# A change to a kernel

A Trainium2 kernel in raw Bass. Each change is traced through the code before it is run; then its result is given, and at the end why.

## The inputs

From the reference program:

~~~python
D_MODEL = 1024
BATCH = 1
SEQ = 2048
DEPTH = 1
DEC_BATCH = 8
DEC_SEQ = 4
PAST_LEN = 4096
PAGE_SIZE = 128
R_HEADS = 8
R_HEAD_DIM = 64
R_WIDTH = R_HEADS * R_HEAD_DIM
DECAY_RANK = 64
ICLR_RANK = 64
SHIFT_WIDTH = 3 * R_WIDTH + DECAY_RANK + ICLR_RANK
GN_EPS = 64e-5
A_HEADS = 8
A_KV_HEADS = 2
A_HEAD_DIM = 64
A_WIDTH = A_HEADS * A_HEAD_DIM
A_GROUP = A_HEADS // A_KV_HEADS
KV_WIDTH = A_KV_HEADS * A_HEAD_DIM
IDX_HEADS = 8
IDX_DIM = 32
TOPK_MAX = 256
Q_BLOCK = 128
PLE_DIM = 256
RMS_EPS = 1e-6
SPLITS = (SHIFT_WIDTH, R_WIDTH, A_WIDTH, KV_WIDTH, KV_WIDTH, IDX_HEADS * IDX_DIM, IDX_DIM, IDX_HEADS, A_WIDTH, D_MODEL, D_MODEL)
N_IN_COLS = SHIFT_WIDTH + R_WIDTH + 2 * A_WIDTH + 2 * KV_WIDTH + IDX_HEADS * IDX_DIM + IDX_DIM + IDX_HEADS + 2 * D_MODEL
kernel_name = "rwkv7_dsa_gated_hybrid_step"
_drawn_inputs = setup_inputs
def setup_inputs(seed: int = 0) -> dict:
    key = jax.random.key(seed)
    ks = jax.random.split(key, 32)
    f32 = jnp.float32
    nrm = lambda i, shape, scale: jax.random.normal(ks[i], shape, f32) * scale
    n_pages = PAST_LEN // PAGE_SIZE
    n_used = DEC_BATCH * n_pages
    n_phys = (n_used * 5) // 4
    perm = jax.random.permutation(ks[0], n_phys)
    page_table = perm[:n_used].reshape(DEC_BATCH, n_pages).astype(jnp.int32)
    return {
        'x_prompt': nrm(1, (BATCH, SEQ, D_MODEL), 1.0),
        'x_sample': nrm(2, (DEC_BATCH, DEC_SEQ, D_MODEL), 1.0),
        'p_prompt': nrm(3, (DEPTH, BATCH, SEQ, PLE_DIM), 1.0),
        'p_sample': nrm(4, (DEPTH, DEC_BATCH, DEC_SEQ, PLE_DIM), 1.0),
        'state_rwkv': nrm(5, (DEPTH, DEC_BATCH, R_HEADS, R_HEAD_DIM, R_HEAD_DIM), 0.5),
        'state_shift': nrm(6, (DEPTH, DEC_BATCH, SHIFT_WIDTH), 1.0),
        'cache_kv': nrm(7, (DEPTH, n_phys, PAGE_SIZE, 2, A_KV_HEADS, A_HEAD_DIM), 1.0),
        'cache_idx_k': nrm(8, (DEPTH, n_phys, PAGE_SIZE, IDX_DIM), 1.0),
        'page_table': page_table,
        'g_pre': 1.0 + nrm(9, (DEPTH, D_MODEL), 0.1),
        'w_in': nrm(10, (DEPTH, D_MODEL, N_IN_COLS), D_MODEL ** -0.5),
        'mu_shift': jax.random.uniform(ks[11], (DEPTH, SHIFT_WIDTH), f32),
        'w0': nrm(12, (DEPTH, R_WIDTH), 0.5),
        'w2': nrm(13, (DEPTH, DECAY_RANK, R_WIDTH), DECAY_RANK ** -0.5),
        'a0': nrm(14, (DEPTH, R_WIDTH), 0.1),
        'a2': nrm(15, (DEPTH, ICLR_RANK, R_WIDTH), ICLR_RANK ** -0.5),
        'k_k': 1.0 + nrm(16, (DEPTH, R_WIDTH), 0.1),
        'k_a': 1.0 + nrm(17, (DEPTH, R_WIDTH), 0.1),
        'r_k': nrm(18, (DEPTH, R_HEADS, R_HEAD_DIM), 0.1),
        'lnx_g': 1.0 + nrm(19, (DEPTH, R_WIDTH), 0.1),
        'lnx_b': nrm(20, (DEPTH, R_WIDTH), 0.01),
        'w_out_rwkv': nrm(21, (DEPTH, R_WIDTH, D_MODEL), R_WIDTH ** -0.5),
        'w_out_dsa': nrm(22, (DEPTH, A_WIDTH, D_MODEL), A_WIDTH ** -0.5),
        'w_out': nrm(23, (DEPTH, D_MODEL, D_MODEL), D_MODEL ** -0.5),
        'g_post': 1.0 + nrm(24, (DEPTH, D_MODEL), 0.1),
        'w_ple': nrm(25, (DEPTH, PLE_DIM, D_MODEL), PLE_DIM ** -0.5),
        'w_ple_gate': nrm(26, (DEPTH, D_MODEL, D_MODEL), D_MODEL ** -0.5),
    }
def setup_inputs(seed=0):
    import zlib
    import numpy as np
    out = dict(_drawn_inputs(seed))
    spreads = {}
    factors = {'k_k': 2.72, 'lnx_b': 8.0}
    for name, (base, spread) in spreads.items():
        noise = np.random.default_rng([zlib.crc32(name.encode()), seed]).standard_normal(out[name].shape)
        drawn = base * np.exp(spread * noise) if base else spread * noise
        out[name] = __import__('jax').numpy.asarray(drawn.astype(out[name].dtype))
    for name, factor in factors.items():
        out[name] = (out[name] * factor).astype(out[name].dtype)
    return out
~~~

## The kernel

This version passes the check below. Parts that the changes do not touch are left out, as marked.

~~~python
import concourse.bass as bass
import concourse.mybir as mybir
import numpy as np
from contextlib import ExitStack
F32 = mybir.dt.float32
BF16 = mybir.dt.bfloat16
I32 = mybir.dt.int32
U8 = mybir.dt.uint8
ALU = mybir.AluOpType
ACT = mybir.ActivationFunctionType
AX = mybir.AxisListType
D, T, PL = 1024, 2048, 256
SB, ST, PAST, PAGE = 8, 4, 4096, 128
NS = SB * ST
RH, HD, RW, SHIFT = 8, 64, 512, 1664
AH, KVH, G = 8, 2, 4
# ... lines 17 to 19 left out
P = 128
# ... lines 21 to 41 left out
NPAR = _row
L_S = PAST + ST
LQ = L_S // 4
# ... lines 45 to 48 left out
        self.eng, self.sem, self.n = eng, sem, 0
# ... lines 50 to 63 left out
class Stage:
# ... lines 65 to 74 left out
    def sb(self, name, shape, dt=F32):
        return self.ctx.enter_context(self.nc.sbuf_tensor(f"{self.name}_{name}", shape, dt))
    def ps(self, name, shape=(P, 512), dt=F32):
        return self.ctx.enter_context(self.nc.psum_tensor(f"{self.name}_{name}", list(shape), dt))
# ... lines 79 to 101 left out
def index_pace():
    out, wide, given = [], 0, 0
# ... lines 104 to 110 left out
def stage_front(nc, t, k, h_t, z_t, z_s, w_idx, w_idx_s, scores, part):
    NPG = PAST // PAGE
    NPH = t["cache_idx_k"].shape[1]
    with Stage(nc, "fro") as s:
# ... lines 115 to 131 left out
        rows, zero = s.sb("rows", [NPAR, P]), s.sb("zero", [P, 13])
# ... lines 133 to 149 left out
        ssq_ok, rms_ok, rstd_ok, scaled, turned, put = (s.sem(n) for n in ("ssq_ok", "rms_ok", "rstd_ok", "scaled", "turned", "put"))
# ... lines 151 to 153 left out
        zt_in, packed, key_turned, key_copied, key_stored = s.sems("zt_in", 2), s.sem("packed"), s.sem("key_turned"), s.sem("key_copied"), s.sems("key_stored", 2)
# ... lines 155 to 165 left out
        kv = t["kv_prompt"].rearrange("l b s a h d -> (l b s) (a h d)")
# ... lines 167 to 180 left out
        def load_pages(eng, b, sems, half):
            with eng.Fori(half * 2, half * 2 + 2) as two:
                found = [eng.value_load(table[0:1, bass.ds(two * 8 + (b * NPG + a), 1)], min_val=0, max_val=NPH - 1)
                         for a in range(8)]
                for a, page in enumerate(found):
                    eng.dma_start(pages[b][32 * (a % 4):32 * (a % 4) + 32, bass.ds(two * 2 + a // 4, 1), :],
                                  idx_rows[bass.ds(page, 1), :, :].rearrange("o p c -> p o c")).then_inc(sems[b], 16)
# ... lines 188 to 289 left out
        def _(pe):
# ... lines 291 to 333 left out
            def turn_keys(q, src, m):
                if q >= 2:
                    pe.wait_ge(key_copied, 2 * (q - 1))
                for a, j in enumerate(KEY_BLOCKS):
                    n = block_columns(j)[1]
                    last = pe.transpose(wk[2 + q % 2][0:m, a * P:a * P + n], src[0:n, a, 0:m], k.ident[0:n, 0:n])
                last.then_inc(key_turned, 1)
# ... lines 341 to 491 left out
        def _(dve):
# ... lines 493 to 522 left out
            def copy_keys(q, m, w_out):
# ... lines 524 to 526 left out
                tp = wk[2 + q % 2]
# ... lines 528 to 646 left out
class RwkvFeatures:
# ... lines 648 to 664 left out
    def shift(self, dve, it, prev, cur):
# ... lines 666 to 752 left out
class GroupNorm:
    def __init__(self, s, k, m):
        self.k, self.m = k, m
        E = [P, 4, m]
        self.y, self.ysq, self.mean, self.gate, self.gth, self.bias = (
            s.sb("g_" + n, E) for n in ("y", "ysq", "mean", "gate", "gth", "bias"))
# ... lines 759 to 796 left out
    def finish(self, eng, it, out):
        y = self.y[:, :, :]
        eng.wait_ge(self.g_inv, it + 1)
        eng.tensor_tensor(y, y, self.mean[:, :, :], ALU.mult).then_inc(self.g_n, 1)
        eng.wait_ge(self.g_n, it + 1)
        eng.tensor_tensor(y, y, self.par("lnx_g"), ALU.mult).then_inc(self.g_g, 1)
        eng.wait_ge(self.g_g, it + 1)
        eng.wait_ge(self.g_bias, it + 1)
        eng.tensor_tensor(y, y, self.bias[:, :, :], ALU.add).then_inc(self.g_b, 1)
        eng.wait_ge(self.g_b, it + 1)
        eng.wait_ge(self.g_sil, it + 1)
        eng.tensor_tensor(out, y, self.gate[:, :, :], ALU.mult).then_inc(self.g_out, 1)
# ... lines 809 to 812 left out
def stage_rwkv(nc, t, k, z_t, y_t, weights):
# ... lines 814 to 816 left out
    with Stage(nc, "rwk") as s:
        E = [P, 4, P]
# ... lines 819 to 851 left out
        bias = [s.sb(f"bias{i}", E) for i in range(3)]
# ... lines 853 to 868 left out
        q_ok, q_copied, u_ok, u_copied, o_half, o_ok, st, keep, y_ok, y_copied = (
# ... lines 870 to 888 left out
        def rows(p):
            return slice(C * p, C * p + C)
# ... lines 891 to 959 left out
        def _(pool):
            pool.memset(state[0][:, :, :, :], 0.0).then_inc(st, 1)
            pool.memset(e_in[:, :, :, 0:1], 1.0).then_inc(zeroed, 1)
            def shifted(m, i):
# ... lines 964 to 1046 left out
        def _(pe):
# ... lines 1048 to 1075 left out
            def turn_keys(m):
                pe.wait_ge(kbt_ok, 2 * m + 1)
                pe.wait_ge(tha_ok, min(m + 2, NT))
                if m >= 3:
                    pe.wait_ge(y2_ok, m - 2)
                for c in range(NC):
                    last = pe.transpose(xx[:, 1, P * c:P * c + P], kbt[:, 0, c, :, :].rearrange("p a t -> p (a t)"), k.ident[:, :])
                last.then_inc(k_turned, 1)
# ... lines 1084 to 1136 left out
            def open_chunk(n, c):
# ... lines 1138 to 1144 left out
                for e in range(2):
                    for p in range(4):
                        pe.matmul(qy[rows(p), e, 0:64], g[rows(p), e, c, 0, 0, :], v_tok[n % 3][rows(p), c, half_of(e)], start=True, stop=False,
                                  skip_group_check=True)
# ... lines 1149 to 1653 left out
class MergeWeights:
# ... lines 1655 to 1660 left out
    def room(self, name, shape):
        return self.ctx.enter_context(self.nc.sbuf_tensor(name, shape, F32, side="right"))
    def rows(self, name):
        return self.t[name][0].rearrange("(c p) d -> p c d", p=P)
# ... lines 1665 to 1674 left out
def stage_merge(nc, t, k, z_t, z_s, y_t, y_s, weights, rest):
# ... lines 1676 to 1679 left out
    W = 2 * P
    with Stage(nc, "mrg") as s:
# ... lines 1682 to 1686 left out
        part = s.sb("part", [P, W])
# ... lines 1688 to 1694 left out
        after = q[:, :, :, :].rearrange("p q t c -> p (q t c)")
        y_tok = after[0:NS, 0:RW]
        g_y, g_sq, g_mean = (after[:, RW + 4 * NS * i:RW + 4 * NS * i + 4 * NS].rearrange("p (a c) -> p a c", a=4) for i in range(3))
        po, pw, pg = s.ps("po", [P, D]), s.ps("pw", [P, D]), s.ps("pg", [P, D])
# ... lines 1699 to 1720 left out
        def rows(tile):
            return NS if tile == SAMPLE else P
# ... lines 1723 to 1878 left out
        def _(act):
# ... lines 1880 to 1898 left out
            for i, tile in enumerate(ORDER):
# ... lines 1900 to 1916 left out
                act.activation(x_t[:, :, 0:n], pg[:, 0:KD * n].rearrange("p (c n) -> p c n", c=KD), ACT.Copy).then_inc(xt_c, 1)
# ... lines 1918 to 1924 left out
        def _(dve):
            def thanks(g):
                return sum(KD * (3 if SAMPLE in tiles else 1) for tiles in GROUPS[0:g])
            def merge(g, d):
# ... lines 1929 to 1942 left out
                dve.tensor_tensor(mrg[g % 2][:, d, 0:m], mrg[g % 2][:, d, 0:m], part[:, 0:m], ALU.add).then_inc(m_ok, 1)
# ... lines 1944 to 1950 left out
            E = [P, RW8, HD]
# ... lines 1952 to 1992 left out
            def finish_norm():
# ... lines 1994 to 2001 left out
                dve.tensor_tensor(g_y, g_y, rest.bias[:, :, :], ALU.add).then_inc(scaled, 1)
# ... lines 2003 to 2016 left out
            for i, tile in enumerate(ORDER):
# ... lines 2018 to 2029 left out
                dve.scalar_tensor_tensor(x2[0:n, :], po[0:n, :], ssq[0:n, 1:2], g_post[0:n, :], ALU.mult, ALU.mult).then_inc(n_ok, 1)
# ... lines 2031 to 2039 left out
class AttendInputs:
    def __init__(self, nc, ctx):
        def sb(name, shape):
            return ctx.enter_context(nc.sbuf_tensor(name, shape, F32))
        self.kt, self.v = sb("att_kt", [P, T]), sb("att_v", [P, NT, P])
        self.qt = [sb(f"att_qt{i}", [P, 4, P]) for i in range(2)]
class SampleReady:
    PAGES = 60
    def __init__(self, nc, ctx):
        def sb(name, shape, dt=F32):
            return ctx.enter_context(nc.sbuf_tensor(name, shape, dt, side="right"))
        self.qd, self.qf = sb("sat_qd", [P, SB, 4, NS]), sb("sat_qf", [P, SB, ST, KVH, G])
        self.same, self.own = sb("sat_same", [P, NS]), sb("sat_own", [NS, 2])
        self.table = sb("sat_table", [1, SB * PAST // PAGE], I32)
        self.bw = sb("sat_bw", [P, SB, 4, 257], BF16)
        self.bias = nc.dram_tensor("sat_bias", [4, SB, ST, AH, 4 * 257], BF16).ap()
class SampleRest:
    def __init__(self, nc, const):
        self.rows = nc.dram_tensor("rws_sc", [SB * RH, 6 * ST * HD], F32).ap()
        self.y_rows = nc.dram_tensor("rws_yc", [SB * RH, ST * HD], F32).ap()
        self.bias, self.gate = const("rws_bias", [P, 4, NS]), const("rws_gate", [P, 4, NS])
def stage_sample_start(nc, t, k, z_t, z_s, part, ahead, rest, early):
    QK = PAST // 4
    with Stage(nc, "sst") as s:
# ... lines 2064 to 2066 left out
        before, shift = s.sb("before", [SB, SHIFT]), s.sb("shift", [SB, SHIFT])
        prev, cur = s.sb("prev", [P, 13, NS]), s.sb("cur", [P, 13, NS])
        zg, th = s.sb("zg", [P, 4, NS]), s.sb("th", [P, 4, NS])
        last_t, decay = s.sb("last_t", [P, 13, SB]), s.sb("decay", [P, 4, NS])
        tok = s.sb("tok", [NS, RH, 6, HD])
        bias = s.sb("bias", [P, 4, 257], BF16)
        row, rowf = s.sb("row", [NS, 1], I32), s.sb("rowf", [NS, 1])
        made, tab_in, masked, mask_out = s.sem("made"), s.sem("tab_in"), s.sem("masked"), s.sem("mask_out")
        pa, pb = s.ps("pa", [P, 2048]), s.ps("pb", [P, 2048])
        step, ld, wl, ready, shifted, shift_c, turned, copied_a, copied_v, row_out, row_pool, outs, prefetched = (
            s.sem(n) for n in ("step", "ld", "wl", "ready", "shifted", "shift_c", "turned", "copied_a", "copied_v", "row_out", "row_pool", "outs", "prefetched"))
        dec_ok, packed, tanhed, gated, gate_ok, bias_ok = (
            s.sem(n) for n in ("dec_ok", "packed", "tanhed", "gated", "gate_ok", "bias_ok"))
        block = s.block()
        q_rows = z_t[Z_Q:Z_Q + 4].rearrange("j (e d) c -> d (j e) c", e=2)
        def put_rows(eng, b, sem):
            eng.dma_start(rest.rows[RH * b:RH * b + RH, :].rearrange("h (q t c) -> t (h q) c", q=6, t=ST),
                          tok[ST * b:ST * b + ST, :, :, :].rearrange("t h q c -> t (h q) c")).then_inc(sem, 16)
        @block.sync
        def _(sp):
            sp.dma_start(before[:, :], t["state_shift"][0]).then_inc(ld, 16)
            sp.dma_start(early.table[:, :], t["page_table"].rearrange("b n -> (b n)").rearrange("(o n) -> o n", o=1)).then_inc(tab_in, 16)
# ... lines 2089 to 2091 left out
            sp.dma_start(ahead.kt[:, :], z_t[Z_K, :, 1:1 + T]).then_inc(prefetched, 16)
            sp.dma_start(ahead.v[:, :, :], t["kv_prompt"].rearrange("l b (n p) a h d -> p (l b n) a (h d)", p=P)[:, :, 1, :])\
              .then_inc(prefetched, 16)
            for b in range(2):
# ... lines 2096 to 2107 stand in the diff
            sp.wait_ge(outs, 16)
            sp.wait_ge(tab_in, 16)
        @block.gpsimd
        def _(pool):
            pool.memset(w2a2[:, :], 0.0).then_inc(ready, 1)
            pool.iota(row[:, :], pattern=[[0, 1]], base=0, channel_multiplier=1).then_inc(made, 1)
            by_row = early.bias.rearrange("g b t h c -> (g b t) h c")
            pool.wait_ge(masked, 2)
            for h in range(AH):
                pool.dma_start(by_row[:, h, :], bias[:, :, :].rearrange("p k o -> p (k o)")).then_inc(mask_out, 16)
            pool.wait_ge(copied_a, 3)
            pool.wait_ge(copied_v, 3)
# ... lines 2120 to 2125 left out
        def _(pe):
            pe.wait_ge(ld, 16)
# ... lines 2128 to 2155 stand in the diff
            for n in range(0, 6, 2):
                act.wait_ge(turned, n + 1)
                act.activation(tok[:, :, PLACE[n], :], pb[0:NS, 512 * (n % 4):512 * (n % 4) + 512].rearrange("p (h c) -> p h c", h=RH),
                               ACT.Copy).then_inc(copied_a, 1)
        @block.vector
        def _(dve):
            chain = Chain(dve, step)
            by_seq = lambda a: a.rearrange("p j (b c) -> p j b c", c=ST)
            dve.tensor_copy(by_seq(cur[:, :, :]), z_s[:, 0:13, :, 1:5]).then_inc(packed, 1)
            dve.tensor_copy(last_t[:, :, :], z_s[:, 0:13, :, 4:5].rearrange("p j b o -> p j (b o)")).then_inc(packed, 1)
            dve.tensor_copy(by_seq(zg[:, :, :]), z_s[:, Z_GR:Z_GR + 4, :, 1:5]).then_inc(packed, 1)
            at = [slice(NS * g, NS * g + NS) for g in range(4)]
            for g in range(4):
                chain.mark(dve.tensor_scalar(whole[at[g], g:QK], part[at[g], 0:QK - g], FAR, None, ALU.max))
# ... lines 2170 to 2178 left out
            dve.tensor_copy(bias[:, :, 256:257].rearrange("p k o -> p (k o)"), whole[:, QK:QK + ST]).then_inc(masked, 1)
            dve.wait_ge(shifted, 1)
            dve.tensor_copy(z_s[:, 0:13, :, 0:1].rearrange("p j b o -> p j (b o)"),
                            pa[:, 0:13 * SB].rearrange("p (j b) -> p j b", b=SB)).then_inc(shift_c, 1)
            dve.wait_ge(shift_c, 1)
            dve.tensor_copy(by_seq(prev[:, :, :]), z_s[:, 0:13, :, 0:4]).then_inc(packed, 1)
            dve.wait_ge(packed, 4)
# ... lines 2186 to 2189 left out
            for n in range(1, 6, 2):
                dve.wait_ge(turned, n + 1)
                dve.tensor_copy(tok[:, :, PLACE[n], :], pb[0:NS, 512 * (n % 4):512 * (n % 4) + 512].rearrange("p (h c) -> p h c", h=RH))\
                   .then_inc(copied_v, 1)
            dve.wait_ge(f.f_bonus, 1)
            dve.tensor_tensor(rest.bias[:, :, :], f.bonus[:, :, :], f.par("lnx_b"), ALU.add).then_inc(bias_ok, 1)
# ... lines 2196 to 2200 left out
            chain.link(dve.tensor_scalar(row[:, :], row[:, :], 2, 1, ALU.logical_shift_right, ALU.bitwise_and))
            chain.link(dve.tensor_copy(rowf[:, :], row[:, :]))
# ... lines 2203 to 2210 stand in the diff
    BUFS = 3
    GP = NPG // 4
    SHARE = (slice(0, 3), slice(3, 6), slice(6, 8))
    scale = float(HD ** -0.5)
    with Stage(nc, "sat") as s:
# ... lines 2216 to 2222 stand in the diff
        pt, pt_n = s.sb("pt", [P, GP, P]), s.sb("pt_n", [ST, P])
        most, less, sum_a, sum_b, wgt = (s.sb(n, [P, SB]) for n in ("most", "less", "sum_a", "sum_b", "wgt"))
        parts = [s.sb(f"parts{i}", [P, P + 1]) for i in range(2)]
        peak, peaks = s.sb("peak", [1, NS]), s.sb("peaks", [1, 4, NS])
# ... lines 2227 to 2233 stand in the diff
            s.sem(n) for n in ("turned", "scored", "s_read", "peaked", "exped", "exp_n", "flipped", "flip_n", "copied", "weighed", "kept"))
        m_turned, peak_ok, spread, w_sub, w_ok, joined, j_step, o_ok, o_turned, tanhed, gated = (
            s.sem(n) for n in ("m_turned", "peak_ok", "spread", "w_sub", "w_ok", "joined", "j_step", "o_ok", "o_turned", "tanhed", "gated"))
        block = s.block()
        kv_rows = t["cache_kv"][0].rearrange("n p a h d -> n p (a h d)")
        FIRST = early.PAGES - NPG
        def rows(g):
            return slice(32 * g, 32 * g + 32)
        def load(eng, b, at, sem):
# ... lines 2243 to 2253 stand in the diff
            load(sp, 1, range(FIRST, NPG), rest_in)
            sp.dma_start(v_new[:, :, :], t["kv_sample"].rearrange("l b s a h d -> s (l b) a (h d)")[:, :, 1, :]).then_inc(vn_in, 16)
            for b in range(2, SB):
                load_pages(sp, b, 0)
        @block.gpsimd
        def _(pool):
            for b in range(2, SB):
# ... lines 2261 to 2291 stand in the diff
                        pe.matmul(po[rows(g), 0:P], pt[:, x, rows(g)], kv[b % BUFS][:, GP * g + x, P:2 * P], start=(x == 0),
                                  stop=(x == GP - 1 and g < 3), skip_group_check=True)
                pe.matmul(po[rows(3), 0:P], pt_n[:, rows(3)], v_new[:, b, :], start=False, stop=True, skip_group_check=True)\
                  .then_inc(weighed, 1)
            def turn_peaks(b):
                pe.wait_ge(s_read, b + 1)
                pe.transpose(end[0:1, 0:P], most[:, b:b + 1], k.ident[:, :]).then_inc(m_turned, 1)
            def spread_peaks(b):
                pe.wait_ge(peak_ok, 2 * b + 2)
                pe.matmul(end[:, P:P + 1], peaks[:, :, :].rearrange("b g q -> b (g q)"), k.ident[0:1, 0:1], start=True, stop=True)\
                  .then_inc(spread, 1)
            def join(b):
                pe.wait_ge(kept, 2 * b + 2)
# ... lines 2305 to 2332 stand in the diff
            act.activation(th[:, :, :].rearrange("p j (b c) -> p j b c", c=ST), z_s[:, Z_GA:Z_GA + 4, :, 1:5], ACT.Tanh, scale=0.5).then_inc(tanhed, 1)
            for b in range(SB):
                act.wait_ge(peaked, b + 1)
                act.activation(prob[b % 2][:, :, :, :].rearrange("p x k i -> p k x i"),
                               seen[b % 2][:, :, 0:256].rearrange("p k (x i) -> p k x i", i=32),
                               ACT.Exp, bias=less[:, b:b + 1], scale=scale, accum_out=sum_a[:, b:b + 1]).then_inc(exped, 1)
                act.activation(prob_n[b % 2][:, :], seen[b % 2][:, :, 256:257].rearrange("p k o -> p (k o)"), ACT.Exp, bias=less[:, b:b + 1],
                               scale=scale, accum_out=sum_b[:, b:b + 1]).then_inc(exp_n, 1)
# ... lines 2341 to 2354 stand in the diff
            dve.memset(ps[:, :, 256:257], 0.0).then_inc(cleared, 1)
            def turn_keys(b, g):
                for who in range(3):
                    if b > 1:
# ... lines 2359 to 2367 stand in the diff
                    dve.wait_ge(spread, b)
                dve.tensor_reduce(peak[:, :], end[0:1, 0:P].rearrange("b (g q) -> b q g", g=4), AX.X, ALU.max).then_inc(peak_ok, 1)
                dve.wait_ge(peak_ok, 2 * b + 1)
                dve.tensor_copy(peaks[:, :, :], peak[:, None, :].to_broadcast([1, 4, NS])).then_inc(peak_ok, 1)
            def below_peak(b):
                dve.wait_ge(spread, b + 1)
                dve.tensor_tensor(wgt[:, b:b + 1], most[:, b:b + 1], end[:, P:P + 1], ALU.subtract).then_inc(w_sub, 1)
            def keep(b):
                dve.wait_ge(weighed, b + 1)
                dve.wait_ge(w_ok, b + 1)
                if b >= 2:
                    dve.wait_ge(joined, b - 1)
                dve.tensor_scalar(parts[b % 2][:, 0:P], po[:, 0:P], wgt[:, b:b + 1], None, ALU.mult).then_inc(kept, 1)
                dve.scalar_tensor_tensor(parts[b % 2][:, P:P + 1], sum_a[:, b:b + 1], sum_b[:, b:b + 1], wgt[:, b:b + 1], ALU.add, ALU.mult)\
                   .then_inc(kept, 1)
            def mask(b):
                dve.wait_ge(scored, b + 1)
                if b >= 2:
                    dve.wait_ge(exp_n, b - 1)
                dve.tensor_tensor_reduce(seen[b % 2][:, :, :], ps[:, :, 0:257], bw[:, b, :, :], 1.0, -3.4e38, ALU.add, ALU.max,
# ... lines 2388 to 2390 left out
            def finish(b):
                dve.wait_ge(joined, b + 1)
                total = po[0:NS, JOIN]
                dve.reciprocal(inv[:, b:b + 1], total[:, P:P + 1]).then_inc(j_step, 1)
                dve.wait_ge(j_step, 3 * b + 1)
                dve.tensor_scalar(share[:, b, :], own[:, :], inv[:, b:b + 1], None, ALU.mult).then_inc(j_step, 1)
                dve.wait_ge(j_step, 3 * b + 2)
                dve.tensor_scalar(o[:, :], total[:, 0:HD], share[:, b, 0:1], None, ALU.mult).then_inc(j_step, 1)
# ... lines 2399 to 2426 stand in the diff
                w = slice(64 * e, 64 * e + 64)
                chain.link(dve.tensor_tensor(y_s[1][w, :, :].rearrange("p a (b c) -> p a b c", c=ST),
                                             end[w, TURN:TURN + SB * NS].rearrange("p (b c a e) -> p a b c e", b=SB, c=ST, e=2)[:, :, :, :, e],
# ... lines 2430 to 2453 left out
def stage_attend(nc, t, k, z_t, z_s, scores, y_t, ahead, early):
    with Stage(nc, "att") as s:
# ... lines 2456 to 2460 left out
        kt, v, qt = ahead.kt, ahead.v, ahead.qt
# ... lines 2462 to 2468 left out
        shift = [s.sb(f"shift{i}", [P, 2]) for i in range(3)]
# ... lines 2470 to 2472 left out
        ps = [[s.ps(f"ps{i}{e}") for e in range(2)] for i in range(2)]
        pt = [s.ps(f"pt{i}") for i in range(2)]
        po = [s.ps(f"po{i}") for i in range(2)]
        q_in, zg_in = s.sems("q_in", 2), s.sems("zg_in", 2)
        scored, s_read, reduced, topped, expd = (s.sem(n) for n in ("scored", "s_read", "reduced", "topped", "expd"))
        turned, weighed, copied_v, copied_a = (s.sem(n) for n in ("turned", "weighed", "copied_v", "copied_a"))
        inv_ok, tanhed, gated, y_done, stored = s.sem("inv_ok"), s.sem("tanhed"), s.sem("gated"), s.sem("y_done"), s.sems("stored", 2)
        sel_step, sel_ok = s.sem("sel_step"), s.sem("sel_ok")
        page_in, tabled, bias_in = s.sem("page_in"), s.sem("tabled"), s.sem("bias_in")
# ... lines 2482 to 2499 left out
        def sample_tables(eng):
            qd, qf = early.qd, early.qf
            chain = Chain(eng, tabled)
            chain.link(eng.memset(qf[:], 0.0))
            chain.link(eng.memset(qd[:], 0.0))
            for g in range(4):
                w = slice(32 * g, 32 * g + 32)
                chain.link(eng.tensor_copy(early.same[w, :], k.ident[w, w]))
            for h in range(AH):
                v_, e = h // G, h % 2
                chain.link(eng.tensor_copy(qf[64 * v_:64 * v_ + 64, :, :, v_, h % G], z_s[64 * e:64 * e + 64, Z_Q + h // 2, :, 1:5]))
                for f in range(2):
                    chain.link(eng.tensor_copy(qd[0:32, :, 2 * v_ + f, h::AH], z_s[64 * e + 32 * f:64 * e + 32 * f + 32, Z_Q + h // 2, :, 1:5]))
            for n in range(1, 4):
# ... lines 2514 to 2522 stand in the diff
                    sp.wait_ge(scored, slice_no[4 * (b - 2) + 3, (b - 2) // 4] + 1)
                    for e in range(2):
                        sp.dma_start(qt[b % 2][64 * e:64 * e + 64, :, :], q_rows[:, 4 * e:4 * e + 4, cols]).then_inc(q_in[b % 2], 16)
                if b >= 2:
# ... lines 2527 to 2532 stand in the diff
            chain = Chain(pool, sel_step)
            chain.link(pool.memset(sel[:, :, :], 0.0))
# ... lines 2535 to 2539 left out
            for b in range(NT):
                cols = slice(b * P, b * P + P)
# ... lines 2542 to 2544 left out
                for a in range(pages_at(b), pages_at(b + 1)):
                    page = pool.value_load(early.table[0:1, a:a + 1], min_val=0, max_val=t["cache_kv"].shape[1] - 1)
# ... lines 2547 to 2550 left out
            pool.wait_ge(page_in, 16 * early.PAGES)
        @block.tensor
        def _(pe):
            def score(n, sl):
# ... lines 2555 to 2565 left out
                last.then_inc(scored, 1)
            def copied(i):
                pe.wait_ge(copied_v if by_vector[i] else copied_a, copy_no[i])
            def turn(i):
# ... lines 2570 to 2576 left out
                last.then_inc(turned, 1)
            def flip(i):
                _, n, _ = units[i]
                pe.wait_ge(inv_ok, n // 4 + 1)
                pe.transpose(pt[i % 2][0:AH, 0:P], inverse[:, :], k.ident[:, :]).then_inc(turned, 1)
            def spread(i, flipped):
# ... lines 2583 to 2585 left out
                last.then_inc(turned, 1)
            def weigh(i):
                _, n, u = units[i]
                b, hh = pairs[n]
                copied(i)
                if hh == 0 and u == 0 and b >= 2:
                    pe.wait_ge(y_done, b - 1)
                for a, kb in enumerate(blocks_of(n, u)):
                    for e in range(2):
                        last = pe.matmul(po[b % 2][64 * e:64 * e + 64, P * hh:P * hh + P], v[:, kb, 64 * e:64 * e + 64],
                                         prob_t[i % 4][:, 256 * e + P * a:256 * e + P * a + P], start=(kb == 0), stop=(kb == b))
                last.then_inc(weighed, 1)
# ... lines 2598 to 2600 left out
            flipped = 0
            for first in range(0, len(units), 2):
                group = [i for i in (first, first + 1) if i < len(units)]
                for i in group:
# ... lines 2605 to 2609 left out
                    elif kind == "flip":
                        flip(i)
                        flipped = i
# ... lines 2613 to 2629 left out
        def _(act):
# ... lines 2631 to 2640 left out
            for n in range(NP):
# ... lines 2642 to 2649 left out
                for i in range(first_unit[n], last_unit[n] + 1):
                    if not by_vector[i]:
                        act.wait_ge(turned, i + 1)
                        room_in_prob_t(act, i)
                        act.activation(halves(prob_t[i % 4][:, :], i), halves(pt[i % 2][:, :], i), ACT.Copy).then_inc(copied_a, 1)
        @block.vector
        def _(dve):
            def mask(n, sl):
# ... lines 2658 to 2660 left out
                dve.wait_ge(scored, z + 1)
                if sl == 0 and n >= 3:
                    dve.wait_ge(turned, last_unit[n - 3] + 1)
# ... lines 2664 to 2673 left out
                dve.tensor_scalar(shift[n % 3][:, :], most[n % 3][:, :], -scale, None, ALU.mult).then_inc(topped, 1)
            def spread_of(b):
                return max(copy_no[i] for i in range(first_unit[4 * b + 3], last_unit[4 * b + 3] + 1) if units[i][0] == "spread")
            def finish(b):
                dve.wait_ge(weighed, turn_no[last_unit[4 * b + 3]])
                dve.wait_ge(copied_v, spread_of(b))
                if b >= 2:
                    dve.wait_ge(stored[b % 2], 32 * (b // 2))
                dve.scalar_tensor_tensor(y_out[b % 2][:, :, :].rearrange("p a c -> p (a c)"), po[b % 2][:, :], 0.5, gate2[:, :],
                                         ALU.mult, ALU.mult).then_inc(y_done, 1)
            def copy(i):
                _, n, _ = units[i]
                b, hh = pairs[n]
                if i == first_unit[n]:
# ... lines 2688 to 2690 left out
                    if hh == 1:
                        dve.wait_ge(tanhed, b + 1)
                        if b:
                            dve.wait_ge(copied_v, spread_of(b - 1))
# ... lines 2695 to 2697 left out
                if by_vector[i]:
                    dve.wait_ge(turned, i + 1)
                if kind == "flip":
                    dve.tensor_copy(inv_t[:, :], pt[i % 2][0:AH, 0:P]).then_inc(copied_v, 1)
                elif kind == "spread":
                    dve.wait_ge(gated, b + 1)
                    dve.tensor_tensor(gate2[:, :], pt[i % 2][:, :], gate[:, :], ALU.mult).then_inc(copied_v, 1)
                elif by_vector[i]:
                    room_in_prob_t(dve, i)
                    dve.tensor_copy(halves(prob_t[i % 4][:, :], i), halves(pt[i % 2][:, :], i)).then_inc(copied_v, 1)
# ... lines 2708 to 2724 left out
def build(nc, t):
    z_t = nc.dram_tensor("z_t", [NB, P, T + 1], F32).ap()
    y_t = nc.dram_tensor("y_t", [2, 4, P, T], F32).ap()
    with ExitStack() as ctx:
        k = Constants()
        def const(name, shape, dt=F32):
            return ctx.enter_context(nc.sbuf_tensor(name, shape, dt))
        k.ident, k.identb, k.heads = const("ident", [P, P]), const("identb", [P, P], BF16), const("heads", [P, P])
# ... lines 2733 to 2739 left out
        z_s = const("z_s", [P, NB, SB, ST + 1])
        y_s = const("y_s0", [P, 4, NS]), const("y_s1", [P, 4, NS])
# ... lines 2742 to 2749 stand in the diff
            early = SampleReady(nc, soon)
            with ExitStack() as hold:
# ... lines 2752 to 2757 stand in the diff
        stage_rwkv(nc, t, k, z_t, y_t, weights)
        stage_merge(nc, t, k, z_t, z_s, y_t, y_s, weights, rest)
# ... lines 2760 to 2762 left out
OUTS = [("y_prompt", (1, T, D)), ("y_sample", (SB, ST, D)), ("kv_prompt", (1, 1, T, 2, KVH, HD)),
        ("idx_k_prompt", (1, 1, T, ID)), ("rwkv_prompt", (1, 1, RH, HD, HD)), ("shift_prompt", (1, 1, SHIFT)),
        ("kv_sample", (1, SB, ST, 2, KVH, HD)), ("idx_k_sample", (1, SB, ST, ID)),
        ("rwkv_sample", (1, SB, RH, HD, HD)), ("shift_sample", (1, SB, SHIFT))]
# ... lines 2767 to 2778 left out
        t[name] = nc.dram_tensor(f"out_{name}", shape, mb.dt.from_np(np.dtype("float32")), kind="ExternalOutput").ap()
# ... lines 2780 to 2782 left out
~~~

## The check

Each version is built for the chip and then run in the instruction-level simulator with its race detector on. The run must end, and the outputs must be finite and agree with the reference within bounds. A version can fail by a data race, a semaphore race, a deadlock, NaN or inf, wrong values, a read of memory that it has not written, or a refusal by the build. The simulator fills memory that was never written with NaN and refuses most reads of bytes that still belong to an earlier tile.

## Change 1, to the kernel above

~~~diff
--- before.py
+++ after.py
@@ -2096,12 +2096,12 @@
                 for e in range(2):
                     sp.dma_start(ahead.qt[b][64 * e:64 * e + 64, :, :], q_rows[:, 4 * e:4 * e + 4, b * P + 1:b * P + 1 + P])\
                       .then_inc(prefetched, 16)
+            sp.wait_ge(shift_c, 2)
+            sp.dma_start(t["shift_sample"].rearrange("l b c -> (l b) c"), shift[:, :]).then_inc(outs, 16)
             sp.wait_ge(copied_a, 3)
             sp.wait_ge(copied_v, 3)
             for b in range(0, SB, 2):
                 put_rows(sp, b, row_out)
-            sp.wait_ge(shift_c, 2)
-            sp.dma_start(t["shift_sample"].rearrange("l b c -> (l b) c"), shift[:, :]).then_inc(outs, 16)
             sp.wait_ge(row_out, 16 * SB // 2)
             sp.wait_ge(row_pool, 16 * SB // 2)
             sp.wait_ge(prefetched, 96)
@@ -2128,28 +2128,30 @@
             for j in range(13):
                 last = pe.transpose(pa[:, j * SB:(j + 1) * SB], before[:, j * P:(j + 1) * P], k.ident[0:SB, 0:SB])
             last.then_inc(shifted, 1)
+            pe.wait_ge(packed, 2)
+            for j in range(13):
+                last = pe.transpose(pb[0:SB, j * P:(j + 1) * P], last_t[:, j, :], k.ident[:, :])
+            last.then_inc(shifted, 1)
             pe.wait_ge(wl, 32)
             f.tensor(pe, 0, [pa[:, 512 + j * NS:512 + (j + 1) * NS] for j in range(8)], pa[:, 1024:1024 + 4 * NS],
                      pa[:, 1536:1536 + 4 * NS])
             pe.wait_ge(f.f_kx, 1)
             pe.wait_ge(dec_ok, 1)
             pe.wait_ge(f.f_kka, 1)
+            pe.wait_ge(shift_c, 2)
             for n, (src, j0) in enumerate(QUANTITIES):
                 if n >= 4:
                     pe.wait_ge(copied_a if n % 2 == 0 else copied_v, n // 2 - 1)
                 for p in range(4):
                     last = pe.transpose(pb[0:NS, 512 * (n % 4) + P * p:512 * (n % 4) + P * p + P], src[:, j0 + p, :], k.ident[:, :])
                 last.then_inc(turned, 1)
-            pe.wait_ge(packed, 4)
-            pe.wait_ge(copied_a, 3)
-            pe.wait_ge(copied_v, 3)
-            for j in range(13):
-                last = pe.transpose(pb[0:SB, j * P:(j + 1) * P], last_t[:, j, :], k.ident[:, :])
-            last.then_inc(shifted, 1)
         @block.scalar
         def _(act):
             act.wait_ge(packed, 3)
             act.activation(th[:, :, :], zg[:, :, :], ACT.Tanh, scale=0.5).then_inc(tanhed, 1)
+            act.wait_ge(shifted, 2)
+            act.wait_ge(shift_c, 1)
+            act.activation(shift[:, :], pb[0:SB, 0:SHIFT], ACT.Copy).then_inc(shift_c, 1)
             f.scalar(act, 0)
             act.wait_ge(f.f_lw, 1)
             act.activation(decay[:, :, :], f.lw[:, :, :], ACT.Exp).then_inc(dec_ok, 1)
@@ -2203,8 +2205,6 @@
             chain.mark(dve.tensor_scalar(early.own[:, 1:2], rowf[:, :], 0.5, None, ALU.mult))
             chain.mark(dve.tensor_scalar(early.own[:, 0:1], rowf[:, :], -0.5, 0.5, ALU.mult, ALU.add))
             chain.catch_up()
-            dve.wait_ge(shifted, 2)
-            dve.tensor_copy(shift[:, :], pb[0:SB, 0:SHIFT]).then_inc(shift_c, 1)
 def stage_sample_attend(nc, t, k, z_s, scores, y_s, early):
     NPG = PAST // PAGE
     NPH = t["cache_kv"].shape[1]
@@ -2216,7 +2216,7 @@
         table, qd, qf, same, own, bw = early.table, early.qd, early.qf, early.same, early.own, early.bw
         held = scores[:, 0:2 * NPG * 2 * P].rearrange("p (i a c) -> p i a c", i=2, c=2 * P)
         kv = [held[:, 0, :, :], held[:, 1, :, :], s.sb("kv2", [P, NPG, 2 * P])[:, :, :]]
-        kt = s.sb("kt", [P, NPG, P])
+        kt = [s.sb(f"kt{i}", [P, NPG, P]) for i in range(2)]
         v_new = s.sb("v_new", [ST, SB, P])
         seen = [s.sb(f"seen{i}", [P, 4, 257]) for i in range(2)]
         prob, prob_n = [s.sb(f"prob{i}", [P, GP, 4, 32]) for i in range(2)], [s.sb(f"prob_n{i}", [P, ST]) for i in range(2)]
@@ -2227,7 +2227,7 @@
         inv, share, o, o_2 = s.sb("inv", [NS, SB]), s.sb("share", [NS, SB, 2]), s.sb("o", [NS, HD]), s.sb("o_2", [NS, SB, 2, HD])
         zg, th, gate = s.sb("zg", [P, 4, NS]), s.sb("th", [P, 4, NS]), s.sb("gate", [P, 4, NS])
         ps, tp, po, end = s.ps("ps", [P, 4, 512]), s.ps("tp", [P, 1024]), s.ps("po"), s.ps("end")
-        PN, JOIN, TURN = slice(P, 2 * P), slice(2 * P, 3 * P + 1), 2 * P
+        PN, JOIN, TURN = slice(3 * P, 4 * P), slice(2 * P, 3 * P + 1), 2 * P
         vn_in, rest_in, cleared, step = s.sem("vn_in"), s.sem("rest_in"), s.sem("cleared"), s.sem("step")
         kv_in = [[s.sems(f"kv_in{i}{g}", 3) for g in range(4)] for i in range(BUFS)]
         turned, scored, s_read, peaked, exped, exp_n, flipped, flip_n, copied, weighed, kept = (
@@ -2243,11 +2243,11 @@
             pages = [eng.value_load(table[0:1, NPG * b + a:NPG * b + a + 1], min_val=0, max_val=NPH - 1) for a in at]
             for a, page in zip(at, pages):
                 eng.dma_start(kv[b % BUFS][:, a:a + 1, :], kv_rows[bass.ds(page, 1), :, :].rearrange("o p c -> p o c")).then_inc(sem, 16)
-        def load_pages(eng, b, who):
+        def load_pages(eng, b, who, quarters=range(4)):
             if b >= BUFS:
                 eng.wait_ge(weighed, b - BUFS + 1)
                 eng.wait_ge(turned, 4 * (b - BUFS) + 4)
-            for g in range(4):
+            for g in quarters:
                 load(eng, b, range(GP * g + SHARE[who].start, GP * g + SHARE[who].stop), kv_in[b % BUFS][g][who])
         @block.sync
         def _(sp):
@@ -2261,31 +2261,34 @@
                 load_pages(pool, b, 1)
         @block.tensor
         def _(pe):
-            def scores_of(b, g):
-                pe.wait_ge(turned, 4 * b + g + 1)
-                if b and g == 0:
+            def scores_of(b):
+                pe.wait_ge(turned, 4 * b + 4)
+                if b:
                     pe.wait_ge(s_read, b)
+                    pe.wait_ge(copied, 3 * b - 2)
                 for f in range(4):
-                    for n in range(4):
-                        pe.matmul(ps[rows(g), n, 0:256], qd[rows(n), b, f, :], kt[rows(n), GP * g:GP * g + GP, 32 * f:32 * f + 32],
-                                  start=(f == 0), stop=(f == 3), skip_group_check=True)
+                    for g in range(4):
+                        for n in range(4):
+                            pe.matmul(ps[rows(g), n, 0:256], qd[rows(n), b, f, :], kt[b % 2][rows(n), GP * g:GP * g + GP, 32 * f:32 * f + 32],
+                                      start=(f == 0), stop=(f == 3), skip_group_check=True)
             def new_scores(b):
                 for n in range(ST):
                     last = pe.matmul(ps[rows(3), n, 256:257], qf[:, b, :, :, :].rearrange("p t v g -> p (t v g)"), z_s[:, Z_K, b, 1 + n:2 + n],
                                      start=True, stop=True, skip_group_check=True)
                 last.then_inc(scored, 1)
-            def weigh(b):
+            def turn_weights(b):
                 pe.wait_ge(exped, b + 1)
                 pe.wait_ge(exp_n, b + 1)
+                pe.transpose(ps[0:ST, 0, PN], prob_n[b % 2][:, :], k.ident[:, :]).then_inc(flip_n, 1)
+                for x in range(GP):
+                    last = pe.transpose(tp[:, P * x:P * x + P], prob[b % 2][:, x, :, :].rearrange("p k i -> p (k i)"), k.ident[:, :])
+                    if x % 4 == 3:
+                        last.then_inc(flipped, 1)
+            def weigh(b):
                 if b:
                     pe.wait_ge(o_ok, b)
                 else:
                     pe.wait_ge(vn_in, 16)
-                pe.transpose(po[0:ST, PN], prob_n[b % 2][:, :], k.ident[:, :]).then_inc(flip_n, 1)
-                for x in range(GP):
-                    last = pe.transpose(tp[:, P * x:P * x + P], prob[b % 2][:, x, :, :].rearrange("p k i -> p (k i)"), k.ident[:, :])
-                    if x % 4 == 3:
-                        last.then_inc(flipped, 1)
                 pe.wait_ge(copied, 3 * b + 3)
                 for x in range(GP):
                     for g in range(4):
@@ -2305,28 +2308,25 @@
                 pe.matmul(po[0:NS, JOIN], same[:, :], parts[b % 2][:, :], start=True, stop=True).then_inc(joined, 1)
             def turn_out(b):
                 pe.wait_ge(o_ok, b + 1)
+                pe.wait_ge(w_sub, min(b + 2, SB))
                 pe.transpose(end[:, TURN + NS * b:TURN + NS * b + NS], o_2[:, b, :, :].rearrange("q e d -> q (e d)"), k.ident[0:NS, 0:NS])\
                   .then_inc(o_turned, 1)
             pe.wait_ge(cleared, 1)
-            for b in range(SB + 1):
+            for b in range(SB + 2):
+                if 1 <= b <= SB:
+                    turn_peaks(b - 1)
+                if b >= 2:
+                    join(b - 2)
+                if 1 <= b <= SB:
+                    turn_weights(b - 1)
+                    spread_peaks(b - 1)
                 if b < SB:
-                    scores_of(b, 0)
+                    scores_of(b)
+                    new_scores(b)
                 if b >= 2:
                     turn_out(b - 2)
-                if b:
-                    turn_peaks(b - 1)
-                if b < SB:
-                    scores_of(b, 1)
-                if b:
-                    spread_peaks(b - 1)
+                if 1 <= b <= SB:
                     weigh(b - 1)
-                if b < SB:
-                    scores_of(b, 2)
-                    scores_of(b, 3)
-                    new_scores(b)
-                if b:
-                    join(b - 1)
-            turn_out(SB - 1)
         @block.scalar
         def _(act):
             load_pages(act, 2, 2)
@@ -2341,14 +2341,16 @@
                 act.wait_ge(flip_n, b + 1)
                 if b:
                     act.wait_ge(weighed, b)
-                act.activation(pt_n[:, :], po[0:ST, PN], ACT.Copy).then_inc(copied, 1)
+                act.activation(pt_n[:, :], ps[0:ST, 0, PN], ACT.Copy).then_inc(copied, 1)
                 for h in range(2):
                     act.wait_ge(flipped, 2 * b + h + 1)
                     act.activation(pt[:, 4 * h:4 * h + 4, :].rearrange("p x c -> p (x c)"), tp[:, 512 * h:512 * h + 512], ACT.Copy).then_inc(copied, 1)
                 if BUFS <= b + 2 < SB:
-                    load_pages(act, b + 2, 2)
+                    load_pages(act, b + 2, 2, range(0, 2))
                 act.wait_ge(w_sub, b + 1)
                 act.activation(wgt[:, b:b + 1], wgt[:, b:b + 1], ACT.Exp, scale=scale).then_inc(w_ok, 1)
+                if BUFS <= b + 2 < SB:
+                    load_pages(act, b + 2, 2, range(2, 4))
         @block.vector
         def _(dve):
             chain = Chain(dve, step)
@@ -2359,9 +2361,9 @@
                         dve.wait_ge(kv_in[b % BUFS][g][who], 16 * (SHARE[who].stop - SHARE[who].start) * (b // BUFS + (b % BUFS == 2)))
                 if b == 1 and g == 3:
                     dve.wait_ge(rest_in, 16 * (NPG - FIRST))
-                if b and g == 0:
-                    dve.wait_ge(scored, b)
-                dve.transpose(kt[:, GP * g:GP * g + GP, :], kv[b % BUFS][:, GP * g:GP * g + GP, 0:P]).then_inc(turned, 1)
+                if b >= 2 and g == 0:
+                    dve.wait_ge(scored, b - 1)
+                dve.transpose(kt[b % 2][:, GP * g:GP * g + GP, :], kv[b % BUFS][:, GP * g:GP * g + GP, 0:P]).then_inc(turned, 1)
             def peak_of(b):
                 dve.wait_ge(m_turned, b + 1)
                 if b:
@@ -2399,28 +2401,29 @@
                 dve.wait_ge(j_step, 3 * b + 3)
                 dve.scalar_tensor_tensor(o_2[:, b, :, :], total[:, None, HD:P].to_broadcast([NS, 2, HD]), share[:, b, 1:2],
                                          o[:, None, :].to_broadcast([NS, 2, HD]), ALU.mult, ALU.add).then_inc(o_ok, 1)
-            for b in range(SB + 1):
+            for b in range(SB + 2):
                 if b < SB:
                     turn_keys(b, 0)
-                if b:
+                if b >= 2:
+                    finish(b - 2)
+                if b < SB:
+                    turn_keys(b, 1)
+                if 1 <= b <= SB:
                     peak_of(b - 1)
                 if b < SB:
-                    turn_keys(b, 1)
-                if b:
+                    turn_keys(b, 2)
+                if 1 <= b <= SB:
                     below_peak(b - 1)
                 if b < SB:
-                    turn_keys(b, 2)
                     turn_keys(b, 3)
                 if b == 1:
                     chain.link(dve.tensor_copy(zg[:, :, :].rearrange("p j (b c) -> p j b c", c=ST), z_s[:, Z_GA:Z_GA + 4, :, 1:5]))
                     dve.wait_ge(tanhed, 1)
                     dve.scalar_tensor_tensor(gate[:, :, :], th[:, :, :], 1.0, zg[:, :, :], ALU.add, ALU.mult).then_inc(gated, 1)
-                if b:
-                    keep(b - 1)
                 if b < SB:
                     mask(b)
-                if b:
-                    finish(b - 1)
+                if 1 <= b <= SB:
+                    keep(b - 1)
             dve.wait_ge(o_turned, SB)
             dve.wait_ge(gated, 1)
             for e in range(2):
@@ -2514,9 +2517,6 @@
                 chain.link(eng.tensor_copy(qd[32 * n:32 * n + 32, :, :, :], qd[0:32, :, :, :]))
         @block.sync
         def _(sp):
-            for g in range(4):
-                sp.dma_start(early.bw[32 * g:32 * g + 32, :, :, :].rearrange("p b k o -> p b (k o)"),
-                             early.bias[g].rearrange("b t h c -> (t h) b c")).then_inc(bias_in, 16)
             for b in range(NT):
                 cols = slice(b * P + 1, b * P + 1 + P)
                 if b >= 2:
@@ -2527,6 +2527,10 @@
                     sp.wait_ge(gated, b - 1)
                 for e in range(2):
                     sp.dma_start(zg[b % 2][64 * e:64 * e + 64, :, :], g_rows[:, 4 * e:4 * e + 4, cols]).then_inc(zg_in[b % 2], 16)
+                if 4 <= b < 8:
+                    g = b - 4
+                    sp.dma_start(early.bw[32 * g:32 * g + 32, :, :, :].rearrange("p b k o -> p b (k o)"),
+                                 early.bias[g].rearrange("b t h c -> (t h) b c")).then_inc(bias_in, 16)
             sp.wait_ge(bias_in, 64)
         @block.gpsimd
         def _(pool):
@@ -2742,8 +2746,9 @@
         rest = SampleRest(nc, const)
         model, wide = ExitStack(), ExitStack()
         h_t = model.enter_context(nc.sbuf_tensor("h_t", [P, KD, HT_W], F32, side="right"))
-        part = wide.enter_context(nc.sbuf_tensor("part", [P, LQ], F32))
         scores = wide.enter_context(nc.sbuf_tensor("scores", [P, SCORE_W], F32))
+        brief = ExitStack()
+        part = brief.enter_context(nc.sbuf_tensor("part", [P, LQ], F32))
         stage_front(nc, t, k, h_t, z_t, z_s, w_idx, w_idx_s, scores, part)
         model.close()
         with ExitStack() as soon:
@@ -2752,6 +2757,7 @@
                 ahead = AttendInputs(nc, hold)
                 stage_sample_start(nc, t, k, z_t, z_s, part, ahead, rest, early)
                 stage_attend(nc, t, k, z_t, z_s, scores, y_t, ahead, early)
+            brief.close()
             stage_sample_attend(nc, t, k, z_s, scores, y_s, early)
         wide.close()
         weights = MergeWeights(nc, t, ctx)
~~~

### Trace

1. Hunks in order.
- sst `sync`: the `shift_sample` store (`shift_c` 2, `outs`) moves ahead of `put_rows`.
- sst PE: the `last_t` transposes into `pb` move up behind `packed` 2; `shift_c` 2 now guards the QUANTITIES loop.
- sst ACT/DVE: the `pb`→`shift` copy moves from DVE to ACT.
- sat: `kt` becomes two buffers; `PN` becomes 384:512 and moves from `po` to `ps` bank 0.
- `load_pages` takes quarters.
- PE: `scores_of` covers all quarters; `turn_weights` is split off `weigh`; `turn_out` gains a `w_sub` wait; loop order changes, SB+2 trips.
- ACT: `pt_n` is copied from `ps`; loads split round `w_ok`.
- DVE: `kt[b % 2]`, `scored` b-1, `finish` one trip later, `keep` after `mask`.
- att sync: the `early.bw` loads move into trips 4 to 7.
- build: `part` sits above `scores` in `brief`, closed before sat.

2. sst: can two engines' increments confuse `shift_c`? DVE makes the first after `shifted` 1; ACT runs `act.wait_ge(shift_c, 1)` before its copy, so its increment is always second. DVE's own wait for 1 therefore means its own increment. `packed` comes from DVE alone: cur, then last_t, so 2 covers `last_t`.

3. `pb` reuse. The 13 transposes fill `pb[0:8, 0:1664]`, banks 0 to 3. ACT reads after `shifted` 2. QUANTITIES overwrites from n=0, only after `pe.wait_ge(shift_c, 2)`. Between them `f.tensor` writes `pa` from column 512 on, while DVE's copy into `z_s` reads `pa` bank 0 only. These two share no bank. The removed waits (`packed` 4, `copied_a`, `copied_v`) guarded `pb` after the QUANTITIES copies; the transposes now come first, so there is nothing left there to guard.

4. Does ACT stall in front of `f.scalar`? It needs PE's second set (`ld`, `packed` 2) and DVE's z_s copy (`shifted` 1). The printed DVE lines before that copy wait on nothing from ACT; lines 2170 to 2178 are left out. `sync` waits for `shift_c` 2, reads `shift`, and still waits `outs` 16. `shift` is wholly written by one ACT copy of [8, 1664]. No cycle appears.

5. `kt`: turn_keys(2) writes kt[0] after `scored` 1, that is, after batch 0's scores; turn_keys(7) writes kt[1] after `scored` 6, batch 5. PE matmuls complete in program order by the Trainium skill on TensorE, so `scored` from `new_scores` covers the `kt` reads.

6. Scores accumulation: f is now outermost, with `start=(f == 0)` for each (g, n). Each pair is its own bank n × quadrant g, so 16 open groups never share a zero region, which the Trainium skill on PSUM gives as bank × quadrant. `new_scores` starts in quadrant 3 after f=3, clearing bits but no data. Column 256 elsewhere stays at the memset zeros.

7. Does the `prob_n` transpose into `ps` bank 0 collide? turn_weights(b-1) waits `exped` b; that exp follows `peaked`, taken from the mask's output, and turn_peaks(b-1) has already waited `s_read` b, so DVE has left `ps`. ACT then reads columns 384:512. scores_of(b) waits `copied` 3b-2: for b=1 that is 1, batch 0's `pt_n` copy; for b=7 it is 19 = 3*6+1. The next mask follows those scores. At b=SB no scores follow. Closed by `pe.wait_ge(copied, 3 * b - 2)`.

8. `tp` and `pt`. turn_weights(b) is issued after weigh(b-1), which waited `copied` 3b, so both halves have been read. The halves are banks 0 and 1; the increments at x=3 and x=7 separate them. ACT overwrites `pt_n` and `pt` for batch b after `weighed` b, the matmuls of batch b-1.

9. `po` bank: trip b does join(b-2), then weigh(b-1). Join waits `kept` 2b-2, so keep(b-2) has read columns 0:128. weigh(b-1) waits `o_ok` b-1, so finish(b-2) has read JOIN columns 256:385. keep(b-1) waits `weighed` b. DVE and PE alternate. Join's start clears quadrant 0 bits when no group is open.

10. `end` bank, trip b: turn_peaks(b-1) waits `s_read` b, and DVE issues below_peak(b-2) before mask(b-1), so the former read is done. spread_peaks(b-1) waits `peak_ok` 2b, after peak_of's read. below_peak(b-1) then reads column 128 while, in trip 8, where no scores_of stands between, PE could reach turn_out(b-2). Is that a collision? The new wait `w_sub` min(b, 8) demands below_peak(b-1). For the last, b=9, it is min(9, 8)=8. peak_of(b) needs `m_turned` b+1, later on PE than turn_out(b-2).

11. Deadlock, by trips.
- b=0: turn_keys(0), scores(0), mask(0).
- b=1: turn_peaks(0), ACT exp(0), turn_weights(0), spread(0); DVE meanwhile does peak_of(0), below_peak(0), turn_keys(1,3); then scores(1), weigh(0), mask(1), keep(0).
- b=2: DVE finish(0) precedes turn_keys(2,1) and needs join(0); PE reaches join(0) after turn_peaks(1) and waits `kept` 2, from keep(0) in trip 1. weigh(1) needs `o_ok` 1, from finish(0).
- b=9: join(7) after keep(7) of DVE trip 8, then finish(7), turn_out(7).
ACT's loads for batch b+2 wait `weighed` b and `turned` 4b, both implied by earlier work; its copies come before the loads. No cycle.

12. Loads: every (slot, quarter, who) semaphore keeps its DMA count under the split. Quarters 2 and 3 repeat already satisfied waits, so kv reuse stays guarded by `weighed` and `turned`.

13. `bw`: the loads cover all four 32-row groups, b=4..7, and `sp.wait_ge(bias_in, 64)` stays. The first printed reader is mask(0) in sat. `early.bias` is produced in sst, as before.

14. Space: `kt` adds 16,384 bytes while freeing `part` returns 4,100 (1025 floats). SCORE_W and several constants are left out, so the sat total cannot be formed. Stack order holds: `part` lies above `scores`, `ahead` above `part`, and `hold` closes before `brief`. The last printed use of `part` is in sst.

15. The forecast is a pass. The riskiest new access is the `prob_n` transpose parked in `ps` bank 0 between score batches; `pe.wait_ge(copied, 3 * b - 2)` closes it on the ACT side and `s_read` on the DVE side. What remains is the unsummable space total and the left-out lines.

Verdict before the run: it passes the check (chance of passing: 83 in 100).

### Result

The version passed the check. It also gave the right result on a Trainium2 chip.

## Why change 1 passed

A near version failed with a data race:

~~~text
PsumBankConflict: PSUM bank conflict (core 0): DVE READ(sat_end) and the earlier PE WRITE(sat_end) both use PSUM bank 7, partitions 0-31, and nothing orders them: the earlier instruction is PE instruction #6021 and engine DVE is only synchronized with PE instructions through #6020.
Prior Instruction I-20994 :  PE Matmult wait:S[sat_o_ok]>=7 out=[dt.float32@sat_end_set+448:[[512, 128], [1, 32]]] in=[dt.float32@ident_set:[[128, 32], [1, 32]], dt.float32@sat_o_2_set+768:[[1024, 32], [1, 128]]] start_tensor_calc=True stop_tensor_calc=True is_transpose=True tile_size=(32, 128) tile_position=(0, 0)  update:S[sat_o_turned]++1
[cut]
~~~

From that version to this one:

~~~diff
--- before.py
+++ after.py
@@ -2309,4 +2309,5 @@
             def turn_out(b):
                 pe.wait_ge(o_ok, b + 1)
+                pe.wait_ge(w_sub, min(b + 2, SB))
                 pe.transpose(end[:, TURN + NS * b:TURN + NS * b + NS], o_2[:, b, :, :].rearrange("q e d -> q (e d)"), k.ident[0:NS, 0:NS])\
                   .then_inc(o_turned, 1)
~~~

The likeliest break was the `sat_end` bank in the drain trip. There PE runs `spread_peaks(7)`, then, with no `scores_of` in between, `turn_out(6)`, while DVE runs `below_peak(7)`, which reads `end[:, P:P + 1]` after `spread` 8. `o_ok` 7 comes from `finish(6)`, which DVE issues before `below_peak(7)`, so it cannot cover that read.

The added `pe.wait_ge(w_sub, min(b + 2, SB))` waits for 8 increments, the eighth being `below_peak(7)`'s own.

The near version lacks only this line. Its message names the transpose with `wait:S[sat_o_ok]>=7`, output offset 448 = 256 + 32·6, so `turn_out(6)`. DVE is synchronized only through #6020, the PE instruction just before it, so `spread_peaks(7)`; the one DVE read of `end` that waits for `spread` 8 is `below_peak(7)`. In trips below 8, `scores_of(b)` waits `turned` 4b + 4, which follows `below_peak(b - 1)` on DVE. In the earlier kernel `turn_out` preceded `turn_peaks`, and `o_ok` covered the previous batch's read.

The rule, from the message and the Trainium skill on PSUM, is that two engines' accesses to one bank and quadrant must be ordered, even at different columns.

The trace in hindsight. The forecast was right. Step 10 decided it: it asked about `below_peak(b-1)` against `turn_out(b-2)` and closed it with `w_sub`, 8 in both last trips.

Step 3 is false in part: "The removed waits (`packed` 4, `copied_a`, `copied_v`) guarded `pb`". `packed` counts DVE copies into `cur`, `last_t`, `zg` and `prev`; it guarded `last_t`, written by increment 2, and the new `packed` 2 does that.

Step 4 rested on DVE lines left out, and step 7 on the left-out end of `mask`. Step 14 could not sum the space; the result settles that it fits, and the pass shows no fault from the left-out lines.

To carry over. When a PE loop is reordered so that a write shares a PSUM bank with another engine's read, check the drain trips separately: work that ordered the pair in the earlier trips may be skipped there, and what orders the pair there must cover that very read.
